# A change to a kernel

A Trainium2 kernel in raw Bass. Each change is traced through the code before it is run; then its result is given, and at the end why.

## The inputs

From the reference program:

~~~python
D_MODEL = 1024
BATCH = 1
SEQ = 256
DEPTH = 1
DEC_BATCH = 8
DEC_SEQ = 1
PAST_LEN = 1024
PAGE_SIZE = 128
HEAD_DIM = 64
A_HEADS = 8
A_WIDTH = A_HEADS * HEAD_DIM
A_DECAY_RANK = 64
A_ICLR_RANK = 64
A_GATE_RANK = 128
A_GN_EPS = 64e-5
B_HEADS = 8
B_KV_HEADS = 2
B_GROUP = B_HEADS // B_KV_HEADS
B_WIDTH = B_HEADS * HEAD_DIM
KV_WIDTH = B_KV_HEADS * HEAD_DIM
CMP_BLOCK = 32
CMP_HIDDEN = 128
SEL_BLOCK = 64
SEL_RATIO = SEL_BLOCK // CMP_BLOCK
TOP_N = 16
WINDOW = 512
Q_BLOCK = 128
FORCE_SCORE = 1e4
N_BUCKETS = 32
MAX_EXACT = N_BUCKETS // 2
MAX_DISTANCE = 1024
N_EXPERTS = 32
TOP_K = 4
D_FF = 1024
SWIGLU_ALPHA = 1.702
SWIGLU_LIMIT = 7.0
MOE_CHUNK = 128
NORM_EPS = 1e-6
NEG_INF = -1e30
A_COLS = (A_WIDTH, A_WIDTH, A_WIDTH, A_DECAY_RANK, A_ICLR_RANK, A_GATE_RANK)
A_PROJ = 3 * A_WIDTH + A_DECAY_RANK + A_ICLR_RANK + A_GATE_RANK
B_PROJ = B_WIDTH + 6 * KV_WIDTH + 3 * B_HEADS
GATE_PROJ = 2 * D_MODEL
MIX_COLS = (A_PROJ, B_PROJ, GATE_PROJ)
~~~

The reference program's inputs, by name, type and shape:

~~~text
x_prompt: float32 [1, 256, 1024]
x_sample: float32 [8, 1, 1024]
cache_cmp_kv: float32 [1, 80, 128, 2, 2, 64]
cache_sel_kv: float32 [1, 80, 128, 2, 2, 64]
state_win_kv: float32 [1, 8, 512, 2, 2, 64]
state_rwkv: float32 [1, 8, 8, 64, 64]
state_rwkv_shift: float32 [1, 8, 1792]
page_table: int32 [8, 8]
norm_attn: float32 [1, 1024]
w_in: float32 [1, 1024, 5144]
mu_shift: float32 [1, 1792]
w0: float32 [1, 512]
w_decay_up: float32 [1, 64, 512]
a0: float32 [1, 512]
w_iclr_up: float32 [1, 64, 512]
w_gate_up: float32 [1, 128, 512]
k_k: float32 [1, 512]
k_a: float32 [1, 512]
r_k: float32 [1, 8, 64]
ln_x_w: float32 [1, 512]
ln_x_b: float32 [1, 512]
pe_cmp_k: float32 [1, 32, 64]
pe_cmp_v: float32 [1, 32, 64]
w_cmp_k1: float32 [1, 2048, 128]
w_cmp_k2: float32 [1, 128, 64]
w_cmp_v1: float32 [1, 2048, 128]
w_cmp_v2: float32 [1, 128, 64]
rel_bias: float32 [32, 8]
w_br_a: float32 [1, 512, 1024]
w_br_b: float32 [1, 512, 1024]
w_out: float32 [1, 1024, 1024]
norm_ffn: float32 [1, 1024]
w_router: float32 [1, 1024, 32]
b_router: float32 [1, 32]
w_up: float32 [1, 32, 1024, 2048]
b_up: float32 [1, 32, 2048]
w_down: float32 [1, 32, 1024, 1024]
b_down: float32 [1, 32, 1024]
norm_final: float32 [1024]
~~~

## The kernel

This version passes the check below. Parts that the changes do not touch are left out, as marked.

~~~python
import math
from contextlib import ExitStack
import numpy as np
import concourse.bass as bass
from concourse import mybir
F32 = mybir.dt.float32
BF16 = mybir.dt.bfloat16
I32 = mybir.dt.int32
U32 = mybir.dt.uint32
ALU = mybir.AluOpType
ACT = mybir.ActivationFunctionType
AX = mybir.AxisListType.X
P = 128
D = 1024
KD = D // P
TP, TS = 256, 8
T = TP + TS
TILES = [(0, P), (P, P), (TP, TS)]
# ... lines 19 to 78 left out
def build(nc, a, o, scratch):
    ctx = ExitStack()
    with ctx:
# ... lines 82 to 106 left out
        psum = ctx.enter_context(nc.psum_tensor("bank", [P, 8, 512], F32))
        banks = [psum[:, i, :] for i in range(8)]
        masks = sb(ctx, "masks", [P, 3 * P + 11 * CH])
        ident, mean_m, ones_m = (masks[:, P * j:P * j + P] for j in range(3))
# ... lines 111 to 114 left out
        after = P
# ... lines 116 to 181 left out
        halves_of = (slice(0, HD), slice(HD, P))
        def state_rows(t, u):
            c0 = HD // 2 * HD * (u // 2)
            return t.rearrange("b h i j -> (b h) (i j)")[u % 2::2, c0:c0 + HD // 2 * HD]
        def filled(bank, n):
            for _ in range(n):
                nc.tensor.matmul(bank[:, 0:2 * P], ident, masks[:, 0:2 * P], start=True, stop=True)
        def gate_weights(sp, g):
            c0 = 3096 + 256 * g
            sp.dma_start(C["gate_w"][:, g % 2], a["w_in"][0][:, c0:c0 + 256].rearrange("(k p) n -> p k n", p=P)).then_inc(C["gate_in"][g % 2], 16)
        def rwkv():
            C["w1"], C["w2"] = sb(front, "w_cmp1", [P, 2, 16, P]), sb(front, "w_cmp2", [P, 2, HD])
            C["idx"] = sb(front, "block_rows", [P, 8, 2], U32)
            C["gate_w"] = C["w1"][:].rearrange("p a b c -> p (a b c)").rearrange("p (r k n) -> p r k n", r=2, k=KD)
            C["gate_in"] = [sem(f"gate_w_in{i}", True) for i in range(2)]
            C["hT"] = sb(front, "hT", [P, KD, T])
            xf = x[:].rearrange("p a b -> p (a b)")
            late = gT[:].rearrange("p a b -> p (a b)")
            C["raw"] = [z.rearrange("p (t c) -> p t c", t=2) for z in (xf[:, 0:2048], late[:, 0:2048])]
            C["w_in"], C["idx_ok"] = sem("cmp_w_in", True), sem("block_rows_ready", True)
            C["raw_in"] = [sem(f"blocks_in{i}", True) for i in range(8)]
            C["ysm"] = sb(front, "sample_yh", [P, HD // 2])
            small = pT[:, 8:10, :].rearrange("p a b -> p (a b)")
            C["sS"] = late[:, 2048:4096].rearrange("p (i j) -> p i j", j=HD)
            C["vec"], C["val"], C["sa"] = small[:, 0:320].rearrange("p (a j) -> p a j", j=HD), small[:, 320:352], small[:, 352:384]
            C["s_in"], C["wkv_out"] = sem("sample_state_in", True), sem("state_written", True)
            with ExitStack() as st:
                ps = sb(st, "shifted", [P, NA_T, T])
                ar = sb(st, "rw_at_rt", [P, 2, 4, T])
                q = {"gate": C["gate"], "k2": sb(st, "rw_k2", [P, 4, T])}
                bk = sb(st, "rw_bt_kt", [P, 2, 4, T])
                q["bt"], q["kt"] = bk[:, 0], bk[:, 1]
                wc = sb(st, "chunk_decay", [P, 4, 4])
                av = sb(st, "at_tok_av", [P, 16, 2, HD])
                br = sb(st, "bt_tok_rb", [P, 16, 2, HD])
                vt, ktt = sb(st, "v_tok", [P, 16, HD]), sb(st, "kt_tok", [P, 16, HD])
                r, k, v = ps[:, 0:4], ps[:, 4:8], ps[:, 8:12]
                project(ps, ar, q, wc, av, br, vt, ktt, r, k, v)
                rwkv_chunks(ar, q, bk, wc, av, br, vt, ktt, r, v)
        def project(ps, ar, q, wc, av, br, vt, ktt, r, k, v):
            with nc.Block() as block, ExitStack() as st:
                hT = C["hT"]
                w = sb(st, "w_group", [P, 3, KD, 256])
                rows = sb(st, "prm_rows", [NPRM, P])
                ss = sb(st, "square_sums", [P, 3])
                sig, ia = (sb(st, "rw_" + n, [P, 4, T]) for n in ("sig", "a"))
                later = C["w1"][:].rearrange("p a b c -> p (a b c)")
                wd, wg, carry = later[:, 0:512], later[:, 512:1024], later[:, 1024:1024 + TP]
                act_in = later[:, 1280:1280 + 2 * T].rearrange("p (a b) -> p a b", a=2)
                kk, cum = (later[:, z:z + 4 * T].rearrange("p (a b) -> p a b", a=4) for z in (1808, 1808 + 4 * T))
                omm, mp = sb(st, "one_minus_mu", [P, NA_T]), sb(st, "prev_times_mu", [P, NA_T, TS])
                smc = sb(st, "sample_columns", [P, 6, 4 * TS])
                sample_cols = lambda i: smc[:, i, :].rearrange("p (b m) -> p m b", m=4)
                flat = lambda z: z[:].rearrange("p a b c -> p (a b c)")
                shift_rows = flat(av)[0:TS, 0:AP_COLS]
                shift_out = flat(br)[0:9, 0:AP_COLS]
                small = pT[:, 8:10, :].rearrange("p a b -> p (a b)")[:, 0:352]
                sqk = ar[:, 1]
                groups = [[12, 13], *([j, j + 1] for j in (4, 6, 0, 2, 8, 10, 18, 20, 22, 14, 16)), [GT]]
                tiles = [j for ts in groups for j in ts]
                group_of = {j: g for g, ts in enumerate(groups) for j in ts}
                c_of = lambda j: P * j
                n_of = lambda j: 24 if j == GT else P
                aux = (0, 1, 6, 7)
                x_in = [sem(f"x_in{t}") for t in range(3)]
                const_in, prm_in, prm2_in, sh_in, lw_in, ca_in = (sem(z) for z in ("const_in", "prm_in", "prm2_in", "rw_shift_in", "rw_w_in", "carry_in"))
                w_in = [sem(f"w_in{i}") for i in range(3)]
                sq, root = sem("squares"), sem("roots")
                prmT, pv, hTp, hT_ok = sem("prm_turned"), sem("prev_turned"), sem("h_turned"), sem("h_ready")
                proj, evict = sem("proj_done"), sem("proj_evicted")
                ps_ok, lin, lora, lev = Signal("lora_shift_done"), sem("lora_in_ready"), sem("lora_done"), sem("lora_evicted")
                sq_ok, kkn = sem("kk_squares_ready"), sem("kk_sum_done")
                pre, exps, pv_read = Signal("cum_ready"), sem("exps_done"), Signal("prev_read")
                kvp, kv_ok, shp, sh_ok = sem("kv_turned"), sem("kv_ready"), sem("shift_turned"), sem("shift_ready")
                sh_out = sem("shift_stored")
                smr, smp, sm_ok = Signal("sample_ready"), sem("sample_turned"), sem("sample_rows_ready")
                smc_ok = sem("sample_columns_ready")
                tin, tokp, tk_a, tk_d = Signal("tok_inputs_ready"), sem("tok_turned"), sem("tok_ready_act"), sem("tok_ready_dve")
                kks = sem("kk_sums_read")
                pages, cols8 = sb(st, "pages", [P, 2], I32), sb(st, "cols8", [P, 8])
                pg_in = sem("pages_in")
# ... lines 263 to 268 stand in the diff
                id_in, ag_in, diag_ok, sc_done, sc_ok = (sem("norm_" + n) for n in ("ident_in", "gain_in", "diag_ready", "scale_done", "scale_ready"))
                set_ok, hA_d, hA_a = sem("norm_consts_set"), sem("raw_h_dve"), sem("raw_h_act")
                @block.sync
                def _(sp):
                    sp.dma_start(masks[:, 0:P], a["c_masks"][:, 0:P]).then_inc(id_in, 16)
                    sp.dma_start(x[0:TS, 2, :], a["x_sample"][:, 0, :]).then_inc(x_in[2], 16)
                    sp.dma_start(x[:, 0, :], a["x_prompt"][0, 0:P, :]).then_inc(x_in[0], 16)
                    sp.dma_start(x[:, 1, :], a["x_prompt"][0, P:TP, :]).then_inc(x_in[1], 16)
                    for g, ts in enumerate(groups):
                        n = sum(n_of(j) for j in ts)
                        if g == 1:
                            sp.wait_ge(x_in[1], 16)
                        if g == 3:
                            sp.dma_start(masks[:, P:], a["c_masks"][:, P:]).then_inc(const_in, 16)
                            sp.dma_start(wd[0:64, :], a["w_decay_up"][0]).then_inc(lw_in, 16)
                            sp.dma_start(wd[64:P, :], a["w_iclr_up"][0]).then_inc(lw_in, 16)
                            sp.dma_start(wg, a["w_gate_up"][0]).then_inc(lw_in, 16)
                            sp.dma_start(carry, a["c_carry"]).then_inc(ca_in, 16)
                        if g >= 3:
                            sp.wait_ge(proj, sum(len(ts2) for ts2 in groups[:g - 2]))
                        sp.dma_start(w[:, g % 3, :, 0:n],
                                     a["w_in"][0][:, c_of(ts[0]):c_of(ts[0]) + n].rearrange("(k p) n -> p k n", p=P)).then_inc(w_in[g % 3], 16)
                    for t in range(2):
                        sp.dma_start(pages[:, t:t + 1],
                                     bass.AP(a["page_table"].tensor, 32 * t, [[1, 32], [0, 4], [1, 1]])).then_inc(pg_in, 16)
                    sp.dma_start(cols8[:], a["c_cols"][:, 4:12]).then_inc(pg_in, 16)
                    sp.wait_ge(kv_ok, 6)
                    for b, name in enumerate(("cmp", "sel", "win")):
                        for t in range(2):
                            sp.dma_start(o[name + "_p"][0, 0, P * t:P * t + P].rearrange("t a g d -> t (a g d)"),
                                         kvtok[:, t, 256 * b:256 * b + 256]).then_inc(outs.sem, 16)
                        dst = o["win_s"][0, :, 511] if name == "win" else o[name + "_s"][0, :, 0]
                        sp.dma_start(dst.rearrange("t a g d -> t (a g d)"),
                                     kvtok[0:TS, 2, 256 * b:256 * b + 256]).then_inc(outs.sem, 16)
                    outs.n += 16 * 9
                @block.gpsimd
                def _(pool):
                    pool.dma_start(shift_rows, a["state_rwkv_shift"][0]).then_inc(sh_in, 16)
                    for name, n in (("norm_attn", 8), ("mu_shift", 14), ("w0", 4), ("a0", 4), ("k_k", 4), ("k_a", 4), ("r_k", 4)):
                        src = a[name][0].flatten() if len(a[name].shape) > 2 else a[name][0]
                        pool.dma_start(rows[PRM[name]:PRM[name] + n, :], src.rearrange("(r c) -> r c", c=P)).then_inc(prm_in, 16)
                    for kc in range(KD):
                        if kc == 0:
                            pool.wait_ge(sc_ok, 1)
                            pool.wait_ge(hA_d, 1 + KD // 2)
                            pool.wait_ge(hA_a, KD // 2)
                        nc.gpsimd.tensor_tensor(hT[:, kc, :], hA[:, kc, :], scale[:], ALU.mult).then_inc(hT_ok, 1)
                    pool.wait_ge(smr.sem, 1)
                    for i, src in enumerate((kk, cum, q["k2"], r, v)):
                        nc.gpsimd.tensor_copy(sample_cols(i + 1), src[:, :, TP:T]).then_inc(smc_ok, 1)
                    pool.wait_ge(sh_ok, 4)
                    pool.dma_start(o["shift_p"][0], shift_out[0:1, :]).then_inc(sh_out, 16)
                    pool.dma_start(o["shift_s"][0], shift_out[1:9, :]).then_inc(sh_out, 16)
                    last = len(groups) - 1
                    pool.wait_ge(w_in[last % 3], 16 * (last // 3 + 1))
                    pool.dma_start(o["win_s"][0, :, 0:511].rearrange("b (u v) a g d -> b u (v a g d)", u=7),
                                   a["state_win_kv"][0, :, 1:512].rearrange("b (u v) a g d -> b u (v a g d)", u=7)).then_inc(win_copied, 16)
                    pool.wait_ge(sh_out, 32)
                @block.scalar
                def _(act):
                    act.dma_start(attn_gain[:], a["norm_attn"][0].rearrange("(k p) -> p k", p=P), allow_slow_non_contiguous=True).then_inc(ag_in, 16)
                    for name, n in (("ln_x_w", 4), ("ln_x_b", 4), ("norm_ffn", 8), ("pe_cmp_k", 16), ("pe_cmp_v", 16)):
                        src = a[name][0].flatten() if len(a[name].shape) > 2 else a[name][0]
                        act.dma_start(rows[PRM[name]:PRM[name] + n, :], src.rearrange("(r c) -> r c", c=P)).then_inc(prm2_in, 16)
                    act.wait_ge(one_ok, 1)
                    nc.scalar.activation(one[:], one[:], ACT.Sqrt)
                    def squares(i, t):
                        n = TILES[t][1]
                        sq_tmp = flat(br)[:, 0:D] if i % 2 == 0 else flat(br)[:, D:2 * D]
                        act.wait_ge(x_in[t], 16)
                        if i == 2:
                            act.wait_ge(sq, 1)
                        nc.scalar.activation(sq_tmp[0:n], x[0:n, t, :], ACT.Square, accum_out=ss[0:n, t:t + 1]).then_inc(sq, 1)
                    def rooted(i, t):
                        n = TILES[t][1]
                        act.wait_ge(sq, i + 1)
                        nc.scalar.activation(ss[0:n, t:t + 1], ss[0:n, t:t + 1], ACT.Sqrt, bias=eps[0:n, 0:1], scale=1.0 / D).then_inc(root, 1)
# ... lines 346 to 352 stand in the diff
                    rooted(0, 2)
                    squares(2, 1)
                    rooted(1, 0)
                    rooted(2, 1)
                    def evicted(lo, hi):
                        for i in range(lo, hi):
                            j = tiles[i]
                            n = n_of(j)
                            act.wait_ge(proj, i + 1)
                            nc.scalar.activation(tile_of(j)[0:n], banks[2 + i % 4][0:n, 0:T], ACT.Copy).then_inc(evict, 1)
                    def lora_out(i):
                        m = i % 4
                        act.wait_ge(lora, i + 1)
                        src = banks[aux[i % 4]][:, 0:T]
                        if i < 4:
                            ins = nc.scalar.activation(sig[:, m, :], src, ACT.Sigmoid, bias=col("w0", m))
                        elif i < 8:
                            ins = nc.scalar.activation(ia[:, m, :], src, ACT.Sigmoid, bias=col("a0", m))
                        else:
                            ins = nc.scalar.activation(q["gate"][:, m, :], src, ACT.Copy)
                        ins.then_inc(lev, 1)
                    act.wait_ge(ps_ok.sem, 2)
                    nc.scalar.activation(act_in[0:64, 0, :], ps[0:64, 12, :], ACT.Tanh).then_inc(lin, 1)
                    nc.scalar.activation(act_in[64:P, 0, :], ps[64:P, 12, :], ACT.Copy).then_inc(lin, 1)
                    nc.scalar.activation(act_in[:, 1, :], ps[:, 13, :], ACT.Sigmoid).then_inc(lin, 1)
                    act.wait_ge(evict, RAW)
                    evicted(RAW, 6)
                    for i in range(8):
                        lora_out(i)
                    evicted(6, 10)
                    for i in range(8, 12):
                        lora_out(i)
                    evicted(10, 14)
                    for m in range(4):
                        act.wait_ge(kkn, m + 1)
                        nc.scalar.activation(sqk[:, m, :], banks[aux[m]][:, 0:T], ACT.Sqrt).then_inc(kks, 1)
                    evicted(14, 17)
                    act.wait_ge(pre.sem, 1)
                    decay = math.exp(-0.5)
                    nc.scalar.activation(ar[:, 1, :, 0:TP], cum[:, :, 0:TP], ACT.Exp, scale=-decay).then_inc(exps, 1)
                    nc.scalar.activation(q["bt"][:, :, 0:TP], cum[:, :, 0:TP], ACT.Exp, scale=decay).then_inc(exps, 1)
                    nc.scalar.activation(ar[:, 0, :, 0:TP], ar[:, 0, :, 0:TP], ACT.Exp, scale=-decay).then_inc(exps, 1)
                    nc.scalar.activation(sample_cols(0), sig[:, :, TP:T], ACT.Exp, scale=-decay).then_inc(exps, 1)
                    evicted(17, 25)
                    for i, dst in enumerate((vt, av[:, :, 0, :], br[:, :, 0, :], ktt)):
                        act.wait_ge(tokp, 2 * i + 2)
                        if i == 2:
                            act.wait_ge(sh_out, 32)
                        nc.scalar.activation(dst[:, 8:16, :], banks[aux[(2 * i + 1) % 4]].rearrange("p (c f) -> p c f", f=HD), ACT.Copy).then_inc(tk_a, 1)
                @block.vector
                def _(dve):
                    step = stepper(dve, dve_chain)
                    tt_, ts_, stt = nc.vector.tensor_tensor, nc.vector.tensor_scalar, nc.vector.scalar_tensor_tensor
                    nc.vector.memset(one[:], 1.0).then_inc(one_ok, 1)
                    nc.vector.memset(ss[:], 0.0).then_inc(set_ok, 1)
                    nc.vector.memset(eps[:], NORM_EPS).then_inc(set_ok, 1)
                    nc.vector.memset(all_ones[:], 1.0).then_inc(set_ok, 1)
                    dve.wait_ge(ag_in, 16)
                    dve.wait_ge(hs_turned, 1)
                    tt_(hA[:, :, TP:T], banks[7][:, NA_T * TS:(NA_T + KD) * TS].rearrange("p (k t) -> p k t", t=TS),
# ... lines 413 to 419 stand in the diff
                        step(nc.vector.reciprocal(ss[0:n, t:t + 1], ss[0:n, t:t + 1]))
                        ts_(diag[0:n, t0:t0 + n], ident[0:n, 0:n], ss[0:n, t:t + 1], None, ALU.mult).then_inc(diag_ok, 1)
                    dve.wait_ge(sc_done, 1)
                    nc.vector.tensor_copy(scale[:], banks[1][:, 0:T]).then_inc(sc_ok, 1)
                    dve.wait_ge(sc_ok, 1)
                    def evicted_raw(lo, hi):
                        for i in range(lo, hi):
                            dve.wait_ge(proj, i + 1)
                            tt_(tile_of(tiles[i]), banks[2 + i % 4][:, 0:T], scale[:], ALU.mult).then_inc(evict, 1)
                    evicted_raw(0, 2)
                    dve.wait_ge(prmT, 1)
                    nc.vector.tensor_copy(prm[:], banks[6][:, 0:NPRM]).then_inc(prm_ok, 1)
                    dve.wait_ge(prm_ok, 1)
                    mu = prm[:, PRM["mu_shift"]:PRM["mu_shift"] + NA_T]
                    step(ts_(omm[:], mu, -1.0, 1.0, ALU.mult, ALU.add))
                    dve.wait_ge(pv, 1)
                    step(tt_(mp[:], banks[7][:, 0:NA_T * TS].rearrange("p (a b) -> p a b", b=TS),
                             mu[:, :, None].to_broadcast([P, NA_T, TS]), ALU.mult), pv_read)
                    def shifted(i):
                        j = tiles[i]
                        pa, out = tile_of(j), ps[:, j, :]
                        dve.wait_ge(evict, i + 1)
                        step(ts_(out, pa, omm[:, j:j + 1], None, ALU.mult))
                        step(stt(out[:, 1:TP], pa[:, 0:TP - 1], col("mu_shift", j), out[:, 1:TP], ALU.mult, ALU.add))
                        return tt_(out[:, TP:T], out[:, TP:T], mp[:, j, :], ALU.add)
                    for i in range(2):
                        step(shifted(i), ps_ok)
                    evicted_raw(2, RAW)
                    for m in range(4):
                        step(shifted(2 + m))
                        step(ts_(kk[:, m, :], k[:, m, :], col("k_k", m), None, ALU.mult))
                        tt_(sqk[:, m, :], kk[:, m, :], kk[:, m, :], ALU.mult).then_inc(sq_ok, 1)
                    for i in range(6, 10):
                        step(shifted(i))
                    dve.wait_ge(ca_in, 16)
                    for m in range(4):
                        dve.wait_ge(lev, m + 1)
                        step(nc.vector.tensor_tensor_scan(cum[:, m, 0:TP], carry, sig[:, m, 0:TP], 0.0, ALU.mult, ALU.add))
                    for m in range(4):
                        dve.wait_ge(lev, 4 + m + 1)
                        step(ts_(q["k2"][:, m, :], ia[:, m, :], 1.0, col("k_a", m), ALU.subtract, ALU.mult))
                    step(stt(q["k2"][:], q["k2"][:], 1.0, k, ALU.add, ALU.mult))
                    step(tt_(ar[:, 0, :, 0:TP], cum[:, :, 0:TP], sig[:, :, 0:TP], ALU.subtract))
                    for i in range(10, 14):
                        step(shifted(i))
                    dve.wait_ge(kks, 4)
                    step(ts_(sqk, sqk, 1e-12, None, ALU.max))
                    step(nc.vector.reciprocal(sqk, sqk))
                    step(tt_(kk[:], kk[:], sqk, ALU.mult), pre)
                    dve.wait_ge(exps, 4)
                    step(nc.vector.tensor_copy(wc[:], ar[:, 1, :, CH - 1:TP:CH]))
                    step(stt(ar[:, 0, :, 0:TP], ar[:, 0, :, 0:TP], -1.0, kk[:, :, 0:TP], ALU.mult, ALU.mult))
                    step(tt_(ar[:, 1, :, 0:TP], ar[:, 1, :, 0:TP], r[:, :, 0:TP], ALU.mult))
                    step(tt_(q["kt"][:, :, 0:TP], q["k2"][:, :, 0:TP], q["bt"][:, :, 0:TP], ALU.mult))
                    step(tt_(cum[:], kk[:], ia[:], ALU.mult), smr)
                    step(tt_(q["bt"][:, :, 0:TP], q["bt"][:, :, 0:TP], cum[:, :, 0:TP], ALU.mult))
                    by_chunk = lambda z: z[:, :, 0:TP].rearrange("p m (c s) -> p m c s", c=4)
                    wcb = wc[:][:, :, :, None].to_broadcast([P, 4, 4, CH])
                    step(tt_(by_chunk(sig), by_chunk(q["bt"]), wcb, ALU.mult))
                    step(tt_(by_chunk(ia), by_chunk(q["kt"]), wcb, ALU.mult), tin)
                    for i in range(4):
                        dve.wait_ge(shp, i + 1)
                        n = min(512, AP_COLS - 512 * i)
                        nc.vector.tensor_copy(shift_out[:, 512 * i:512 * i + n], banks[aux[i]][0:9, 0:n]).then_inc(sh_ok, 1)
                    for i in range(6):
                        dve.wait_ge(kvp, i + 1)
                        n = TILES[i // 2][1]
                        nc.vector.tensor_copy(kvtok[0:n, i // 2, 384 * (i % 2):384 * (i % 2) + 384], banks[aux[i % 4]][0:n, 0:384]).then_inc(kv_ok, 1)
                    dve.wait_ge(pg_in, 48)
                    for p in range(8):
                        ts_(C["idx"][:, p, :], pages[:], 32.0, cols8[:, p:p + 1], ALU.mult, ALU.add).then_inc(C["idx_ok"], 1)
                    dve.wait_ge(smp, 1)
                    nc.vector.tensor_copy(small, banks[aux[2]][:, 0:352]).then_inc(sm_ok, 1)
                    for i, dst in enumerate((vt, av[:, :, 0, :], br[:, :, 0, :], ktt)):
                        dve.wait_ge(tokp, 2 * i + 1)
                        if i == 2:
                            dve.wait_ge(sh_out, 32)
                        nc.vector.tensor_copy(dst[:, 0:8, :], banks[aux[(2 * i) % 4]].rearrange("p (c f) -> p c f", f=HD)).then_inc(tk_d, 1)
                @block.tensor
                def _(pe):
                    mmul = nc.tensor.matmul
                    pe.wait_ge(id_in, 16)
                    pe.wait_ge(x_in[2], 16)
# ... lines 503 to 518 stand in the diff
                            mm = mmul(banks[1][:, t0:t0 + n], all_ones[0:n, :], diag[0:n, t0:t0 + n], start=True, stop=True)
                        mm.then_inc(sc_done, 1)
                    def turned_rows():
                        pe.wait_ge(prm_in, 16 * 7)
                        pe.wait_ge(prm2_in, 16 * 5)
                        nc.tensor.transpose(banks[6][:, 0:NPRM], rows[:, :], ident[0:NPRM, 0:NPRM]).then_inc(prmT, 1)
                        pe.wait_ge(sh_in, 16)
                        for j in range(NA_T):
                            mm = nc.tensor.transpose(banks[7][:, TS * j:TS * j + TS], shift_rows[:, P * j:P * j + P], ident[0:TS, 0:TS])
                        mm.then_inc(pv, 1)
                    def projected(lo, hi):
                        for i in range(lo, hi):
                            j = tiles[i]
                            g = group_of[j]
                            c, n = c_of(j) - c_of(groups[g][0]), n_of(j)
                            if j == groups[g][0]:
                                pe.wait_ge(w_in[g % 3], 16 * (g // 3 + 1))
                            if i >= 4:
                                pe.wait_ge(evict, i - 3)
                            if i == RAW:
                                pe.wait_ge(hT_ok, KD)
                            for kc in range(KD):
                                if i == 0:
                                    raw_ready(kc)
                                mm = mmul(banks[2 + i % 4][0:n, 0:T], w[:, g % 3, kc, c:c + n], (hA if i < RAW else hT)[:, kc, :], start=(kc == 0), stop=(kc == KD - 1))
                            mm.then_inc(proj, 1)
                    def lora_up(i):
                        cs = slice(P * (i % 4), P * (i % 4) + P)
                        if i >= 4:
                            pe.wait_ge(lev, i - 3)
                        lh, rh = ((wd[0:64, cs], act_in[0:64, 0]), (wd[64:P, cs], act_in[64:P, 0]), (wg[:, cs], act_in[:, 1]))[i // 4]
                        mmul(banks[aux[i % 4]][:, 0:T], lh, rh, start=True, stop=True).then_inc(lora, 1)
                    projected(0, 2)
                    token_scale()
                    turned_rows()
                    projected(2, 6)
                    pe.wait_ge(const_in, 16)
                    pe.wait_ge(lin, 3)
                    pe.wait_ge(lw_in, 48)
                    pe.wait_ge(pv_read.sem, 1)
                    for i in range(8):
                        lora_up(i)
                    projected(6, 10)
                    for i in range(8, 12):
                        lora_up(i)
                    projected(10, 14)
                    pe.wait_ge(lev, 12)
                    for m in range(4):
                        pe.wait_ge(sq_ok, m + 1)
                        mmul(banks[aux[m]][:, 0:T], ones_m, sqk[:, m, :], start=True, stop=True).then_inc(kkn, 1)
                    projected(14, 20)
                    pe.wait_ge(kks, 4)
                    for i in range(4):
                        for j in range(min(4, NA_T - 4 * i)):
                            mm = nc.tensor.transpose(banks[aux[i]][0:9, P * j:P * j + P], pT[:, 4 * i + j, TP - 1:T], ident)
                        mm.then_inc(shp, 1)
                    projected(20, 25)
                    for i in range(6):
                        t0, n = TILES[i // 2]
                        if i < 4:
                            pe.wait_ge(sh_ok, i + 1)
                        else:
                            pe.wait_ge(kv_ok, i - 3)
                        for j in range(3):
                            mm = nc.tensor.transpose(banks[aux[i % 4]][0:n, P * j:P * j + P], tile_of(KVT + 3 * (i % 2) + j)[:, t0:t0 + n], ident)
                        mm.then_inc(kvp, 1)
                    pe.wait_ge(kv_ok, 3)
                    pe.wait_ge(smc_ok, 5)
                    for i in range(6):
                        for u in range(4):
                            g, gs = u % 2, halves_of[u % 2]
                            c0, n = (HD * g, HD) if i < 5 else (HD * g + HD // 2 * (u // 2), HD // 2)
                            mm = mmul(banks[aux[2]][32 * u:32 * u + 32, HD * i:HD * i + n], smc[gs, i, :], ident[gs, c0:c0 + n],
                                      start=True, stop=True)
                    mm.then_inc(smp, 1)
                    pe.wait_ge(tin.sem, 1)
                    for i, src in enumerate((v, ar[:, 0], sig, ia)):
                        for tt in range(2):
                            if i >= 2:
                                pe.wait_ge((tk_d, tk_a)[tt], i - 1)
# ... lines 599 to 602 left out
                            for b in range(8):
                                c, m = 2 * tt + b // 4, b % 4
                                for gs in halves_of:
                                    mm = mmul(banks[aux[(2 * i + tt) % 4]][gs, HD * b:HD * b + HD], src[gs, m, CH * c:CH * c + CH], ident[gs, gs],
                                              start=True, stop=True)
                            mm.then_inc(tokp, 1)
        def rwkv_chunks(ar, q, bk, wc, av, br, vt, ktt, r, v):
            with nc.Block() as block, ExitStack() as st:
# ... lines 611 to 642 left out
                def _(act):
                    copy = lambda dst, src: nc.scalar.activation(dst, src, ACT.Copy)
# ... lines 645 to 740 left out
                def _(pe):
# ... lines 742 to 858 left out
                    for m in range(4):
                        for gs in halves_of:
                            mm = mmul(banks[0][gs, HD * m:HD * m + HD], NS[gs, 12 + m, :], ident[gs, gs], start=True, stop=True)
# ... lines 862 to 886 left out
        def compress(sel, rows, qg, hot, B0, B1, gtok, bin_):
            with nc.Block() as block, ExitStack() as st:
# ... lines 889 to 914 left out
                extra_ok, pe_ok, gl_ok, kc, vc = sem("prompt_pairs_ready"), sem("pe_bias_ready"), sem("hidden_ready"), sem("kc_done"), sem("vc_done")
# ... lines 916 to 956 left out
                def _(act):
                    copy = lambda dst, src: nc.scalar.activation(dst, src, ACT.Copy)
                    for kv in range(2):
                        copy(extra[:, kv, :, 0:NCB], tile_of(KVT + kv)[:, 0:TP].rearrange("p (n r) -> p r n", n=NCB)).then_inc(extra_ok, 1)
                    for b in range(NR // 2):
# ... lines 962 to 969 left out
                        for i in (i for i, at in enumerate(at_half) if at // 2 == b and i in on_act):
                            act.wait_ge(setd, i + 1)
                            if i < 7:
                                nc.scalar.activation(qg[:, i - 3, :], banks[3][:, 0:T], ACT.Copy, scale=SCALE).then_inc(set_a, 1)
# ... lines 974 to 991 left out
                def _(dve):
# ... lines 993 to 1063 left out
                    dve.wait_ge(kc, 1)
# ... lines 1065 to 1069 left out
                def _(pe):
# ... lines 1071 to 1080 left out
                    def setup(i):
# ... lines 1082 to 1089 left out
                        elif i < 7:
                            for g in range(2):
                                h = 4 * g + i - 3
                                mm = mmul(banks[3][HD * g:HD * g + HD, 0:T], ident[:, HD * (h % 2):HD * (h % 2) + HD], qT[:, h // 2, :],
                                          start=True, stop=True)
                        elif i == 7:
                            for t, (t0, n) in enumerate(TILES):
                                mm = nc.tensor.transpose(banks[3][0:n, 32 * t:32 * t + 24], tile_of(GT)[0:24, t0:t0 + n], ident[0:24, 0:24])
                        elif i == 8:
                            pe.wait_ge(y_parts.sem, 2)
                            for u in range(4):
                                us, to = slice(32 * u, 32 * u + 32), 64 * (u % 2) + 32 * (u // 2)
                                mm = mmul(banks[3][to:to + 32, 0:4 * TS].rearrange("p (m b) -> p m b", m=4), ysm[us, :],
                                          ident[us, us].rearrange("p (b m) -> p m b", m=4), start=True, stop=True)
# ... lines 1104 to 1109 left out
                    for b in range(NR // 2):
                        if b % 2 == 0:
                            pe.wait_ge(C["raw_in"][b // 2], 32)
                        for r in (2 * b, 2 * b + 1):
                            if r >= 3:
                                pe.wait_ge((fl_a, fl_d)[(r - 3) % 2], 2 * ((r - 3) // 2) + 1)
                            for kv in range(2):
                                for t in range(2):
                                    c0 = 256 * (r % 4) + P * kv
                                    mm = nc.tensor.transpose(banks[r % 3][:, TP * kv + P * t:TP * kv + P * t + P], raw[b // 2][:, t, c0:c0 + P], ident)
# ... lines 1120 to 1133 left out
                    mm.then_inc(kc, 1)
# ... lines 1135 to 1140 left out
        def attend_prompt(sel, rows, qg, B0, B1, gtok, sc_, sel_in, bin_):
            with nc.Block() as block, ExitStack() as st:
# ... lines 1143 to 1187 left out
                def _(act):
                    def gate(t):
                        act.wait_ge(mtd, t + 1)
                        nc.scalar.activation(gT[:, t, :], gate_bank(t)[:, 0:T], ACT.Tanh, scale=0.5).then_inc(mte, 1)
# ... lines 1192 to 1197 left out
                    def turned(i):
# ... lines 1199 to 1202 left out
                        nc.scalar.activation(pTs[:, i % 4, 0:2 * nk], banks[2 + i % 2][:, 0:2 * nk], ACT.Copy).then_inc(te, 1)
# ... lines 1204 to 1284 left out
                def _(pe):
                    mmul = nc.tensor.matmul
                    def gate(t, lo, hi):
# ... lines 1288 to 1291 left out
                        for kc in range(lo, hi):
                            mm = mmul(gate_bank(t)[:, 0:T], w[:, t // 2 % 2, kc, P * (t % 2):P * (t % 2) + P], C["hT"][:, kc, :], start=(kc == 0), stop=(kc == KD - 1))
# ... lines 1294 to 1305 left out
                    for j in range(4):
                        if j >= 2:
                            pe.wait_ge(cpe, j - 1)
                        for u in range(4):
                            i = 4 * j + u
                            g, r, tt = i // 8, i % 8 // 2, i % 2
                            mm = nc.tensor.transpose(banks[6 + j % 2][0:NCB, P * u:P * u + P], pc[:, g, r, tt, :], ident)
# ... lines 1313 to 1323 left out
                    def turn(i):
# ... lines 1325 to 1328 left out
                        for br in range(2):
                            for kt in range(tt + 1):
                                c = P * ((tt + 1) * br + kt)
                                mm = nc.tensor.transpose(banks[2 + i % 2][:, c:c + P], s_sb[:, i % 4, br, P * kt:P * kt + P], ident)
# ... lines 1333 to 1363 left out
        def attend_samples(sel, qg, B1, sc_, sel_in, br_in):
            with nc.Block() as block, ExitStack() as st:
# ... lines 1366 to 1413 left out
                def _(act):
                    copy = lambda dst, src: nc.scalar.activation(dst, src, ACT.Copy)
# ... lines 1416 to 1506 left out
                def _(pe):
# ... lines 1508 to 1523 left out
                    def turn(gi):
                        j, c = groups[gi]
                        for k in range(4):
# ... lines 1527 to 1537 left out
                            for i in range(4):
                                src = win[b][:, i, 0:P] if c == 2 else sel[:, b, c, i, 0:P]
                                mm = nc.tensor.transpose(banks[4 + k][:, P * i:P * i + P], src, ident)
# ... lines 1541 to 1551 left out
                    for gi in range(6):
# ... lines 1553 to 1557 left out
                        if gi == 3:
                            pe.wait_ge(cp_ok, 1)
                            mmul(banks[3][:, 128:160], group, sc[:], start=True, stop=True)
                            nc.tensor.transpose(banks[3][:, 2 * P:3 * P], sc4[:].rearrange("p a b -> p (a b)"), ident).then_inc(impd, 1)
# ... lines 1562 to 1565 left out
                    for i in range(8):
                        mm = nc.tensor.transpose(banks[4 + i // 4][:, P * (i % 4):P * (i % 4) + P], ss[:, P * i:P * i + P], ident)
# ... lines 1568 to 1573 left out
                    for i in range(4):
                        mm = nc.tensor.transpose(banks[6][:, P * i:P * i + P], sw[:, P * i:P * i + P], ident)
# ... lines 1576 to 1590 left out
                    for g, gs in enumerate(halves_of):
                        mm = mmul(banks[3 + g][gs, 0:P], y[:], ident, start=True, stop=True)
                    mm.then_inc(yt, 1)
        def merge(sel, br_in):
            with nc.Block() as block, ExitStack() as st:
# ... lines 1596 to 1635 left out
                def _(act):
                    nc.scalar.activation(root_w[:], ident[:, 0:1], ACT.Sqrt)
                    for m in range(KD):
                        act.wait_ge(od, m + 1)
                        nc.scalar.activation(xT[:, m, :], banks[m % 2][:, 0:T], ACT.Copy, scale=0.5).then_inc(oe, 1)
                    act.wait_ge(partd, 1)
                    nc.scalar.activation(part[:, 0, :], banks[2][:, 0:T], ACT.Copy).then_inc(part_a, 1)
                @block.vector
                def _(dve):
                    step = stepper(dve, dve_chain)
                    tt_, stt = nc.vector.tensor_tensor, nc.vector.scalar_tensor_tensor
                    nc.vector.tensor_scalar(twice, ident, 2.0, None, ALU.mult).then_inc(twice_ok, 1)
                    nc.vector.memset(fold[:, NEXP:2 * NEXP], 1.0 / (NEXP * D))
                    for g in range(4):
                        gs = slice(NEXP * g, NEXP * g + NEXP)
                        nc.vector.tensor_copy(fold[gs, 0:NEXP], ident[gs, gs])
# ... lines 1652 to 1703 left out
        B, S = {}, {}
# ... lines 1705 to 1725 left out
        def route(st):
# ... lines 1727 to 1758 left out
            def act_routes(act):
                act.wait_ge(ms, 2)
                nc.scalar.activation(ss[:], ss[:], ACT.Sqrt).then_inc(root, 1)
                nc.scalar.activation(warm[:], ident[:, 0:1], ACT.Exp)
                def own_rows(i):
                    t, n, cols = i // 2, TILES[i // 2][1], slice(512 * (i % 2), 512 * (i % 2) + 512)
                    nc.scalar.activation(x[0:n, t, cols], row_banks[i][0:n, :], ACT.Copy).then_inc(te, 1)
                def rows_out(i):
# ... lines 1767 to 1771 left out
                    nc.scalar.activation(h[t][0:n, cols], row_banks[i][0:n, :], ACT.Copy, scale=ss[0:n, t:t + 1]).then_inc(h_ok, 1)
# ... lines 1773 to 1785 left out
                nc.scalar.activation(B["x0"][:], banks[4], ACT.Copy).then_inc(first_ok, 1)
# ... lines 1787 to 1908 left out
            def pe_routes(pe, upper_bias):
# ... lines 1910 to 1916 left out
                for i in range(6):
# ... lines 1918 to 1921 left out
                    for j in range(4):
                        mm = nc.tensor.transpose(row_banks[i][0:n, P * j:P * j + P], xT[:, 4 * (i % 2) + j, t0:t0 + n], ident)
# ... lines 1924 to 1950 left out
                for k in range(4):
                    mm = nc.tensor.transpose(banks[4][:, P * k:P * k + P], B["x0"][:, 256 * (k // 2):256 * (k // 2) + 256].rearrange("s (p c) -> s c p", c=2)[:, k % 2, :], ident)
# ... lines 1953 to 1965 left out
        def expert_tiles(B, S, st, sp_routes, pool_routes, act_routes, dve_routes, pe_routes, gains, dve_routes_more, pool_routes_more, pe_routes_more):
# ... lines 1967 to 1998 left out
            with nc.Block() as block:
# ... lines 2000 to 2090 left out
                def _(act):
                    act_routes(act)
                    def turned_h(e):
                        act.wait_ge(S["h_turned"], e + 1)
                        nc.scalar.activation(B["hT"][:].rearrange("p a b -> p (a b)"), banks[7][:], ACT.Copy).then_inc(S["hT_ready"], 1)
                    def sigmoid(e):
                        act.wait_ge(S["g_ready"], e + 1)
                        nc.scalar.activation(B["sig"][:], B["g"][:], ACT.Sigmoid, scale=1.702).then_inc(S["sig_ready"], 1)
                    def rows(e, wait):
# ... lines 2100 to 2102 left out
                        nc.scalar.activation(B["y"][:], banks[4][:], ACT.Copy).then_inc(S["y_ready"], 1)
                    def picked_rows(e):
                        act.wait_ge(S["x_turned"], e)
                        act.wait_ge(S["picked"], e - LATE)
                        nc.scalar.activation(B["xg"][:], banks[6][:], ACT.Copy).then_inc(S["xg_ready"], 1)
# ... lines 2108 to 2124 left out
                    nc.scalar.activation(root_in[:], ident[:, 0:1], ACT.Sqrt)
                    rows(NEXP - 1, True)
                    copy = lambda dst, bank: nc.scalar.activation(dst, bank[:], ACT.Copy)
                    def further(c, e, first):
                        act.wait_ge(g_ready, c + 1)
                        nc.scalar.activation(B["sig"][:], B["g"][:], ACT.Sigmoid, scale=1.702).then_inc(sig_ready, 1)
# ... lines 2131 to 2134 left out
                    def norm(again):
                        for i, t in enumerate(norm_order):
# ... lines 2137 to 2140 left out
                            nc.scalar.activation(ss[0:n, again, t:t + 1], ss[0:n, again, t:t + 1], ACT.Sqrt, bias=eps[0:n, 0:1], scale=1.0 / D).then_inc(root, 1)
                        act.wait_ge(z_ok, again + 1)
                        act.wait_ge(s_ok, again + 1)
                        nc.scalar.activation(y_out[2][0:TS], gained, ACT.Copy, scale=ss[0:TS, again, 2:3]).then_inc(y_ok[2], 1)
# ... lines 2145 to 2150 left out
                def _(dve):
# ... lines 2152 to 2233 left out
                    def norm(again):
                        for i, t in enumerate(norm_order):
                            n, scale = TILES[t][1], ss[0:TILES[t][1], again, t:t + 1]
                            dve.wait_ge(root, 3 * again + i + 1)
                            if t == 2:
                                nc.vector.reciprocal(scale, scale).then_inc(s_ok, 1)
                            else:
                                step(nc.vector.reciprocal(scale, scale))
                                nc.vector.scalar_tensor_tensor(y_out[t][0:n], x[0:n, t, :], scale, gain[0:n, :], ALU.mult, ALU.mult).then_inc(y_ok[t], 1)
# ... lines 2243 to 2276 left out
                def _(pe):
                    mmul = nc.tensor.matmul
                    def turn_x(e, back=False, picked=False):
# ... lines 2280 to 2285 left out
                        for k in range(4):
                            mm = nc.tensor.transpose(banks[6][:, P * k:P * k + P], B["xg"][:, 256 * (k // 2):256 * (k // 2) + 256].rearrange("s (p c) -> s c p", c=2)[:, k % 2, :], ident)
                        mm.then_inc(S["x_turned"], 1)
                    def turn_h(e):
                        pe.wait_ge(S["h_ready"], e + 1)
                        for k in range(4):
                            mm = nc.tensor.transpose(banks[7][:, P * k:P * k + P], B["h"][:].rearrange("s (p c) -> s c p", c=4)[:, k, :], ident)
# ... lines 2293 to 2430 left out
                    def further(c, e, first):
# ... lines 2432 to 2434 left out
                        for k in range(4):
                            mm = nc.tensor.transpose(banks[6][:, P * k:P * k + P], B["xg"][:, P * k:P * k + P], ident)
# ... lines 2437 to 2449 left out
                        for k in range(4):
                            mm = nc.tensor.transpose(banks[7][:, P * k:P * k + P], B["h"][:, P * k:P * k + P], ident)
# ... lines 2452 to 2501 left out
~~~

## The check

Each version is built for the chip and then run in the instruction-level simulator with its race detector on. The run must end, and the outputs must be finite and agree with the reference within bounds. A version can fail by a data race, a semaphore race, a deadlock, NaN or inf, wrong values, a read of memory that it has not written, or a refusal by the build. The simulator fills memory that was never written with NaN and refuses most reads of bytes that still belong to an earlier tile.

## Change 1, to the kernel above

~~~diff
--- before.py
+++ after.py
@@ -263,6 +263,7 @@
                 prm_ok, hs_turned = sem("prm_ready"), sem("h_samples_turned")
                 one, one_ok = sb(st, "one", [1, 1]), sem("one_set")
                 RAW, turn_bank = 4, (0, 1, 3, 6)
+                turn_at = lambda kc: banks[turn_bank[kc // 2]][:, TP * (kc % 2):TP * (kc % 2) + TP]
                 hA = kvtok[:].rearrange("p a b -> p (a b)")[:, 0:KD * T].rearrange("p (k t) -> p k t", k=KD)
                 attn_gain, eps, all_ones = sb(st, "attn_gain", [P, KD]), sb(st, "norm_eps", [P, 1]), sb(st, "all_ones", [P, P])
                 diag, scale = sb(st, "scale_diag", [P, T]), sb(st, "token_scale", [P, T])
@@ -346,7 +347,7 @@
                     act.wait_ge(ag_in, 16)
                     for kc in range(1, KD, 2):
                         act.wait_ge(hTp, kc + 1)
-                        nc.scalar.activation(hA[:, kc, 0:TP], banks[turn_bank[kc % 4]][:, 0:TP], ACT.Copy, scale=attn_gain[:, kc:kc + 1]).then_inc(hA_a, 1)
+                        nc.scalar.activation(hA[:, kc, 0:TP], turn_at(kc), ACT.Copy, scale=attn_gain[:, kc:kc + 1]).then_inc(hA_a, 1)
                     act.wait_ge(set_ok, 3)
                     squares(0, 2)
                     squares(1, 0)
@@ -413,7 +414,7 @@
                         attn_gain[:].unsqueeze(2).to_broadcast([P, KD, TS]), ALU.mult).then_inc(hA_d, 1)
                     for kc in range(0, KD, 2):
                         dve.wait_ge(hTp, kc + 1)
-                        nc.vector.tensor_scalar(hA[:, kc, 0:TP], banks[turn_bank[kc % 4]][:, 0:TP], attn_gain[:, kc:kc + 1], None, ALU.mult).then_inc(hA_d, 1)
+                        nc.vector.tensor_scalar(hA[:, kc, 0:TP], turn_at(kc), attn_gain[:, kc:kc + 1], None, ALU.mult).then_inc(hA_d, 1)
                     for i, t in enumerate((2, 0, 1)):
                         t0, n = TILES[t]
                         dve.wait_ge(root, i + 1)
@@ -503,16 +504,14 @@
                     for kc in range(KD):
                         mm = nc.tensor.transpose(banks[7][:, TS * (NA_T + kc):TS * (NA_T + kc) + TS], x[0:TS, 2, P * kc:P * kc + P], ident[0:TS, 0:TS])
                     mm.then_inc(hs_turned, 1)
+                    def raw_ready(kc):
+                        pe.wait_ge(*((hA_a, kc // 2 + 1) if kc % 2 else (hA_d, kc // 2 + 2)))
                     for t in range(2):
                         pe.wait_ge(x_in[t], 16)
-                    def raw_ready(kc):
-                        pe.wait_ge(*((hA_a, kc // 2 + 1) if kc % 2 else (hA_d, kc // 2 + 2)))
-                    for kc in range(KD):
-                        if kc >= 4:
-                            raw_ready(kc - 4)
-                        for t in range(2):
-                            mm = nc.tensor.transpose(banks[turn_bank[kc % 4]][:, P * t:P * t + P], x[:, t, P * kc:P * kc + P], ident)
-                        mm.then_inc(hTp, 1)
+                        for kc in range(KD):
+                            mm = nc.tensor.transpose(turn_at(kc)[:, P * t:P * t + P], x[:, t, P * kc:P * kc + P], ident)
+                            if t == 1:
+                                mm.then_inc(hTp, 1)
                     def token_scale():
                         pe.wait_ge(diag_ok, 3)
                         for t0, n in TILES:
~~~

### Trace

1. The diff, hunk by hunk.
 - Hunk 1 adds `turn_at(kc)`: bank `turn_bank[kc // 2]` of (0, 1, 3, 6), columns 256*(kc%2) to 256*(kc%2)+256.
 - Hunk 2: the ScalarE eviction for odd `kc` reads `turn_at(kc)` instead of `banks[turn_bank[kc % 4]][:, 0:TP]`. It writes `hA[:, kc, 0:TP]` and raises `hA_a`.
 - Hunk 3: the VectorE eviction for even `kc` gets the same new source. It raises `hA_d`.
 - Hunk 4: `raw_ready` is defined earlier. The PE transposes now run with `t` outside and `kc` inside, the `raw_ready(kc - 4)` waits are gone, `hTp` rises only for `t == 1`, and the wait on `x_in[t]` sits before each token tile.

2. Names and shapes. `turn_at` reads `turn_bank` from the line above it and `banks` from the outer scope. For kc=0 it gives bank 0 columns 0:256; kc=1 bank 0 256:512; kc=4 bank 3 0:256; kc=7 bank 6 256:512. A bank has 512 fp32 columns, so each half ends inside it. The further slice `[:, P * t:P * t + P]` gives 128 columns, which is the transpose output width of a [128,128] input. The evictions read [128,256] into `hA[:, kc, 0:TP]`, also [128,256]. The operands are legal: SBUF inputs and PSUM output for PE, one PSUM input for each evicting engine. No SBUF is added.

3. Is every byte written before its read? The last trip of the `t` = 0 pass writes kc=7 into bank 6 256:384. The `t` = 1 pass then writes the other 128 columns of each kc, and its increments take `hTp` from 1 to 8. DVE waits `hTp >= kc + 1`: 1, 3, 5, 7. ACT waits 2, 4, 6, 8. The Trainium skill's TensorE page says matmuls start and complete in program order, so `hTp >= kc+1` covers both halves of kc, the `t` = 0 half having been issued 8 transposes earlier. Full data is present.

4. Do the removed waits matter for bytes? Previously kc=4 reused kc=0's columns and needed `raw_ready(0)`. Now all eight kc own separate columns, so no byte is overwritten. The accumulate bits need a look too: an fp32 transpose into one half may clear bits of the whole bank, but clearing bits leaves data alone, and no transpose here adds to earlier data. Values hold.

5. Counts and deadlock. `hA_d` is 1 after the sample columns, then 2, 3, 4, 5 for kc = 0, 2, 4, 6. The pool wait `1 + KD // 2` is 5 and matches. `hA_a` reaches 4, matching `KD // 2`. In `projected(0, 2)`, `raw_ready(0)` waits `hA_d >= 2`, and `raw_ready(7)` waits `hA_a >= 4`. PE waits only on loads before its transposes, and all of them come from the first four sync DMAs. `ag_in`, needed by both evictors, comes from the first DMA on the scalar queue. No cycle appears. `raw_ready` is still defined before `projected` is called.

6. Later bank reuse. i=0 of `projected` writes bank 2, which no transpose uses. i=1 writes bank 3, which holds kc=4 and 5. By then the i=0 loop has called `raw_ready` for all eight kc, so both evictions of bank 3 are finished. `token_scale()` writes bank 1 (kc=2, 3) and `turned_rows()` writes bank 6 (kc=6, 7), both after `projected(0, 2)`. Bank 0 is next written by `lora_up(0)`, later still. Bank 7's sample columns are read before `hA_d` reaches 1, which `raw_ready(0)` exceeds. All of these close.

7. Bank sharing while the turn is in progress. In the `t` = 1 pass PE issues:
 - kc=0 into bank 0, columns 128:256, `hTp` = 1;
 - kc=1 into bank 0, columns 384:512, `hTp` = 2.
 At `hTp` = 1, DVE passes `dve.wait_ge(hTp, kc + 1)` with kc=0 and starts `tensor_scalar(hA[:, 0, 0:TP], turn_at(0), ...)`, which reads bank 0, columns 0:256 on all 128 partitions. What keeps PE's kc=1 transpose away from that read? Nothing sits between the two transposes: the only PE wait in the loop is `pe.wait_ge(x_in[t], 16)`, before the kc loop, and the `raw_ready` wait is gone. In the other direction, DVE waits for 1, not for the 2 that would cover kc=1.

8. Do disjoint columns save it? The Trainium skill's PSUM page says a TensorE write and a VectorE read of the same bank and 32-partition quadrant at once are a collision even at disjoint columns, and asks that PSUM be guarded by bank and quadrant, not by address. Both accesses span all four quadrants of bank 0, so they conflict. The same pair repeats: kc=2 read against kc=3 write in bank 1, kc=4 against kc=5 in bank 3, kc=6 against kc=7 in bank 6.

9. Is there a second conflict between the evictors? At `hTp` = 2 ACT starts `turn_at(1)`, bank 0 columns 256:512. DVE may still be reading 0:256 of the same bank; ACT's wait is only `act.wait_ge(hTp, kc + 1)`, with none on `hA_d`. The PSUM page counts a ScalarE read with a VectorE read on one bank and quadrant as a collision too. Before the change, kc=0 went to bank 0 and kc=1 to bank 1, so adjacent evictions used different banks, and kc=4 came back to bank 0 only after `raw_ready(0)`. The new pairing puts both engines on one bank with no order at all.

10. Could timing hide it? DVE's 256-column read follows its semaphore while PE's next transpose is already queued behind kc=0 and starts at once. Even if PE's write ended before DVE's read began, the ACT read and the long DVE read of the same bank would remain unordered. A detector working from order sees both pairs. One that compared bytes only would see neither, since steps 3 and 4 show disjoint bytes.

11. Weighing. Data, counts, shapes, reuse and termination all hold, so wrong values, NaN and hang have no support. The fault met first is in bank 0: PE's kc=1 write for `t` = 1 against DVE's kc=0 read, followed by ACT's read against DVE's in the same bank. Nothing in the program orders either pair. The expected result is a PSUM bank conflict reported as a data race; the remaining doubt is whether the check flags bank sharing with disjoint columns.

Verdict before the run: it fails with a data race (chance of passing: 20 in 100).

### Result

The version failed with a data race.

~~~text
PsumBankConflict: PSUM bank conflict (core 0): DVE READ(bank) and the earlier PE WRITE(bank) both use PSUM bank 0, partitions 0-31, and nothing orders them: the earlier instruction is PE instruction #18 and engine DVE is only synchronized with PE instructions through #17.
Prior Instruction I-542 :  PE Matmult out=[dt.float32@bank_set+384:[[4096, 128], [1, 128]]] in=[dt.float32@masks_set:[[1088, 128], [1, 128]], dt.float32@x_set+1152:[[3072, 128], [1, 128]]] start_tensor_calc=True stop_tensor_calc=True is_transpose=True tile_size=(128, 128) tile_position=(0, 0)  update:S[h_turned]++1
Current Instruction I-278 : DVE TensorScalarPtr wait:S[h_turned]>=1 out=[dt.float32@kvtok_set:[[2304, 128], [1, 256]]] in=[dt.float32@bank_set:[[4096, 128], [1, 256]], dt.float32@attn_gain_set:[[8, 128], [1, 1]]] op0=AluOpType.mult reverse0=False op1=AluOpType.bypass reverse1=False apply_transpose=False is_tensor_scalar_addr=False is_scalar_tensor_tensor=False is_tensor_tensor_scan=False negate_second_output=False  update:S[raw_h_dve]++1
~~~

## Trying a fix

Step 7 found it: I-278 is DVE's `kc` = 0 read, released by `h_turned` >= 1; I-542 is PE's write at `bank_set+384`, instruction #18, unordered in bank 0. A repair needs one evicting engine per bank, which also cures step 9, and waits covering each bank's last transpose.

~~~diff
--- before.py
+++ after.py
@@ -264,5 +264,5 @@
                 one, one_ok = sb(st, "one", [1, 1]), sem("one_set")
                 RAW, turn_bank = 4, (0, 1, 3, 6)
-                turn_at = lambda kc: banks[turn_bank[kc // 2]][:, TP * (kc % 2):TP * (kc % 2) + TP]
+                turn_at = lambda kc: banks[turn_bank[kc // 4 * 2 + kc % 2]][:, TP * (kc // 2 % 2):TP * (kc // 2 % 2) + TP]
                 hA = kvtok[:].rearrange("p a b -> p (a b)")[:, 0:KD * T].rearrange("p (k t) -> p k t", k=KD)
                 attn_gain, eps, all_ones = sb(st, "attn_gain", [P, KD]), sb(st, "norm_eps", [P, 1]), sb(st, "all_ones", [P, P])
@@ -347,5 +347,5 @@
                     act.wait_ge(ag_in, 16)
                     for kc in range(1, KD, 2):
-                        act.wait_ge(hTp, kc + 1)
+                        act.wait_ge(hTp, (kc | 2) + 1)
                         nc.scalar.activation(hA[:, kc, 0:TP], turn_at(kc), ACT.Copy, scale=attn_gain[:, kc:kc + 1]).then_inc(hA_a, 1)
                     act.wait_ge(set_ok, 3)
@@ -414,5 +414,5 @@
                         attn_gain[:].unsqueeze(2).to_broadcast([P, KD, TS]), ALU.mult).then_inc(hA_d, 1)
                     for kc in range(0, KD, 2):
-                        dve.wait_ge(hTp, kc + 1)
+                        dve.wait_ge(hTp, (kc | 2) + 1)
                         nc.vector.tensor_scalar(hA[:, kc, 0:TP], turn_at(kc), attn_gain[:, kc:kc + 1], None, ALU.mult).then_inc(hA_d, 1)
                     for i, t in enumerate((2, 0, 1)):
~~~

VectorE now reads only banks 0 and 3, after counts 3 and 7; ScalarE reads only banks 1 and 6, after 4 and 8. Those counts cover the last transpose into each bank, and `hTp` still reaches 8. The new risk is reuse of the remapped banks, but `projected` passes all eight `raw_ready` waits before touching them. No count or space changes. A hidden second fault is the only remaining doubt. Chance of passing: 92 in 100.

The patched version passed the check.

The run confirms the repair in the simulator; it was not run on a chip. The patch cures the fault, giving up the overlap of the evictions of `kc` 0, 1, 4 and 5 with the next two transposes of the `t` = 1 pass. "Needs one evicting engine per bank" is too strong: ordering ScalarE behind VectorE would also do. Nor are waits covering each bank's last transpose needed: PE could instead wait for a read before its next write to that bank. "Reads only banks 0 and 3" fits just the `turn_at` evictions: VectorE also reads banks 7 and 1. "No count" changes holds for the semaphores' totals only: the `hTp` counts that the evictions of `kc` 0, 1, 4 and 5 wait for rise by 2.

## Why change 1 failed

The rule that decides, from the Trainium skill's PSUM page, goes by bank and quadrant, not by bytes. Before the change, adjacent `kc` used different banks, and `raw_ready(kc - 4)` guarded each bank's reuse.

A chip would be exposed too: that page gives `PSUM_COLLISION`, status 1004 and mostly wrong data for colliding reads when the accesses overlap in time (not run).

The trace in hindsight. The forecast of a data race was right, and for the reported cause. Step 7 decided it, and step 8 supplied the bank-and-quadrant rule. Step 10's remark that PE's next transpose is "already queued" is a timing guess that carries no weight. The result settles the doubt of step 11: disjoint columns in one bank are flagged. The second fault, step 9's DVE and ACT reads of one bank, appears in no message. The patched version does not have it, since even `kc` use banks 0 and 3 and odd `kc` use banks 1 and 6.

To carry over. When PSUM regions share a bank, check for every access whether each write or read by another engine in the same bank and quadrant is ordered against it, even at disjoint columns.
